# A change to a kernel

A Trainium2 kernel in Tile for eight cores. Each change is traced through the code before it is run; then its result is given, and at the end why.

## The inputs

From the reference program:

~~~python
D_MODEL = 1024
BATCH = 1
SEQ = 1024
DEPTH = 1
CTX_LEN = 256
GRID_W = 64
A_CHUNK = 2 * GRID_W
A_WIDTH = D_MODEL
A_GROUPS = 8
A_GROUP_DIM = A_WIDTH // A_GROUPS
GLA_HEADS = 4
GLA_DK = D_MODEL // 2
GLA_DV = D_MODEL
GLA_HEAD_K = GLA_DK // GLA_HEADS
GLA_HEAD_V = GLA_DV // GLA_HEADS
GLA_GATE_RANK = 16
GLA_TAU = 16.0
GLA_CHUNK = 64
N_EXPERTS = 16
N_EXPERT_GROUPS = 4
EXPERTS_PER_GROUP = N_EXPERTS // N_EXPERT_GROUPS
TOP_K = 2
D_EXPERT = 3 * D_MODEL // 2
MOE_BLOCK = 128
EPS = 1e-6
IN_SIZES = (2 * A_WIDTH, GLA_DK, GLA_DK, GLA_DV, GLA_DV, GLA_GATE_RANK, GLA_GATE_RANK, 2 * D_MODEL)
IN_COLS = sum(IN_SIZES)
kernel_name = "hybrid_gmlp_gla_moe_diffusion_block"
_drawn_inputs = setup_float32
def setup_float32(seed: int = 0) -> dict:
    key = jax.random.key(0)
    ks = iter(jax.random.split(key, 32))
    nrm = lambda shape, std: jax.random.normal(next(ks), shape, jnp.float32) * std
    L = DEPTH
    return {
        "x": nrm((BATCH, SEQ, D_MODEL), 1.0),
        "c": nrm((BATCH, D_MODEL), 1.0),
        "ctx": nrm((BATCH, CTX_LEN, D_MODEL), 1.0),
        "c_ctx": nrm((D_MODEL,), 1.0),
        "w_mod": nrm((L, D_MODEL, 6 * D_MODEL), 0.5 * D_MODEL ** -0.5),
        "b_mod": nrm((L, 6 * D_MODEL), 0.01),
        "g_norm1": 1.0 + nrm((L, D_MODEL), 0.01),
        "g_norm2": 1.0 + nrm((L, D_MODEL), 0.01),
        "w_in": nrm((L, D_MODEL, IN_COLS), D_MODEL ** -0.5),
        "w_gate2": nrm((L, 2, GLA_GATE_RANK, GLA_DK), GLA_GATE_RANK ** -0.5),
        "b_gate2": nrm((L, 2, GLA_DK), 0.1),
        "gla_norm_g": 1.0 + nrm((L, GLA_DV), 0.01),
        "sgu_ln_g": 1.0 + nrm((L, A_WIDTH), 0.01),
        "sgu_ln_b": nrm((L, A_WIDTH), 0.01),
        "sgu_w": nrm((L, A_GROUPS, A_CHUNK, A_CHUNK), A_CHUNK ** -0.5),
        "sgu_b": 1.0 + nrm((L, A_GROUPS, A_CHUNK), 0.01),
        "w_branch_a": nrm((L, A_WIDTH, D_MODEL), A_WIDTH ** -0.5),
        "w_branch_b": nrm((L, GLA_DV, D_MODEL), GLA_DV ** -0.5),
        "b_branch": nrm((L, 2 * D_MODEL), 0.01),
        "w_out": nrm((L, D_MODEL, D_MODEL), D_MODEL ** -0.5),
        "w_router": nrm((D_MODEL, N_EXPERTS), D_MODEL ** -0.5),
        "b_router": nrm((N_EXPERTS,), 0.01),
        "w_exp_gate": nrm((L, N_EXPERTS, D_MODEL, D_EXPERT), D_MODEL ** -0.5),
        "w_exp_up": nrm((L, N_EXPERTS, D_MODEL, D_EXPERT), D_MODEL ** -0.5),
        "w_exp_down": nrm((L, N_EXPERTS, D_EXPERT, D_MODEL), D_EXPERT ** -0.5),
        "g_final": 1.0 + nrm((D_MODEL,), 0.01),
    }
def setup_float32(seed=0):
    import zlib
    import numpy as np
    out = dict(_drawn_inputs(seed))
    spreads = {}
    factors = {'ctx': 3.81,
     'c_ctx': 5.384,
     'g_norm1': 5.775,
     'g_norm2': 18.203,
     'b_gate2': 4.632,
     'gla_norm_g': 99.708,
     'sgu_ln_g': 94.17,
     'sgu_ln_b': 92.332,
     'sgu_b': 64.0,
     'b_branch': 28.855,
     'b_router': 33.769,
     'g_final': 168.021}
    for name, (base, spread) in spreads.items():
        noise = np.random.default_rng([zlib.crc32(name.encode()), seed]).standard_normal(out[name].shape)
        drawn = base * np.exp(spread * noise) if base else spread * noise
        out[name] = __import__('jax').numpy.asarray(drawn.astype(out[name].dtype))
    for name, factor in factors.items():
        out[name] = (out[name] * factor).astype(out[name].dtype)
    return out
def setup_inputs():
    return {k: jnp.asarray(v).astype(jnp.bfloat16) for k, v in setup_float32(0).items()}
~~~

## The kernel

This version passes the check below. Parts that the changes do not touch are left out, as marked.

~~~python
import math
from concourse import mybir
import concourse.bass as bass
from concourse.kernels.custom_comms.mesh import (
    tile_mesh_allgather_device,
    tile_mesh_alltoall_device,
)
BF = mybir.dt.bfloat16
F32 = mybir.dt.float32
I32 = mybir.dt.int32
U32 = mybir.dt.uint32
ALU = mybir.AluOpType
ACTF = mybir.ActivationFunctionType
AXL = mybir.AxisListType
AX = ("core_a", "core_b", "hbm")
RG = [list(range(8))]
EPS = 1e-6
CAP = 192
OV = 64
K = 1024
def input_shard_spec():
    return {
        "x": (None, AX, None),
        "ctx": (None, AX, None),
        "gla_norm_g": (None, AX),
        "w_exp_gate": (None, AX, None, None),
        "w_exp_up": (None, AX, None, None),
        "w_exp_down": (None, AX, None, None),
    }
def kernel(tc, ins, outs):
    nc = tc.nc
    V, S, G, T, SY = nc.vector, nc.scalar, nc.gpsimd, nc.tensor, nc.sync
# ... lines 33 to 35 left out
    dp = tc.tile_pool(name="dram", bufs=1, space=bass.MemoryType.DRAM)
    with sp as sp, bp as bp, pp as pp, dp as dp:
        cnt = [0]
        def small(shape, dt=F32, name=None):
            cnt[0] += 1
            return sp.tile(shape, dt, name=name or f"sm{cnt[0]}")
        def big(shape, dt, off, name):
            return bp.tile(shape, dt, offset=int(off * K), name=name)
        def ps(shape, dt=F32):
            cnt[0] += 1
            return pp.tile(shape, dt, name=f"ps{cnt[0]}", tag="ps")
        def rsqrt(out, src, eps=EPS, steps=3):
            shp = [src.shape[0], src.shape[1]]
            v, t = small(shp), small(shp)
            V.tensor_scalar(v[:], src, eps, None, op0=ALU.add)
            yi = out.bitcast(I32)
            V.tensor_scalar(yi, v[:].bitcast(I32), 1, None, op0=ALU.logical_shift_right)
            V.tensor_scalar(yi, yi, -1.0, float(0x5F3759DF), op0=ALU.mult, op1=ALU.add)
            V.tensor_scalar(v[:], v[:], -0.5, None, op0=ALU.mult)
            for _ in range(steps):
                V.tensor_tensor(t[:], out, out, op=ALU.mult)
                V.tensor_tensor(t[:], t[:], v[:], op=ALU.mult)
                V.scalar_tensor_tensor(out, t[:], 1.5, out, op0=ALU.add, op1=ALU.mult)
        def ag(out, in_, stream=None):
            tile_mesh_allgather_device(tc, out, in_, "R p f -> S p R f", replica_groups=RG, stream=stream)
        def split(hi, lo, src):
            S.copy(hi, src)
            V.tensor_tensor(lo, src, hi, op=ALU.subtract)
        def acc(out, pairs, first=True, last=True):
            n = len(pairs)
            for i, (l, r) in enumerate(pairs):
                T.matmul(out, lhsT=l, rhs=r, start=(first and i == 0), stop=(last and i == n - 1))
# ... lines 68 to 70 left out
        hd = pid // 2
        warm = small([128, 3])
        V.memset(warm[:], 0.0)
        S.activation(warm[:, 2:3], warm[:, 2:3], ACTF.Exp)
        cvec = small([128, 2, 8], BF)
        SY.dma_start(out=cvec[:, 0], in_=ins["c"][0].rearrange("(p k) -> p k", k=8))
# ... lines 77 to 79 left out
        S.dma_start(out=rows[0:8], in_=ins["g_norm1"][0].rearrange("(r p) -> r p", p=128))
# ... lines 81 to 86 left out
        S.dma_start(out=xt[:], in_=ins["x"][0])
        S.dma_start(out=ct[:], in_=ins["ctx"][0])
        S.dma_start(out=rows[8:16], in_=ins["g_norm2"][0].rearrange("(r p) -> r p", p=128))
        S.dma_start(out=rows[16:24], in_=ins["g_final"].rearrange("(r p) -> r p", p=128))
        S.dma_start(out=rows[32:33], in_=ins["gla_norm_g"][0].rearrange("(r p) -> r p", p=128))
# ... lines 92 to 102 left out
        def wcols(dst, c0):
            SY.dma_start(out=dst, in_=wi[:, :, bass.ds(c0, 128)])
        wcols(winK[:], hd * 128 + 2560)
        wcols(winVV[:, 0], pid * 128 + 3072)
        def load_mod2():
            for m in range(2, 6):
                SY.dma_start(out=wmod[:, m], in_=wm[:, :, bass.ds(pid * 128 + 1024 * m, 128)])
# ... lines 110 to 117 left out
        G.affine_select(out=ident[:], in_=ones[:], pattern=[[1, 128]], compare_op=ALU.is_equal, fill=0.0, base=0, channel_multiplier=-1)
# ... lines 119 to 123 left out
        G.affine_select(out=mask[:, 0], in_=ones[:], pattern=[[1, 128]], compare_op=ALU.is_ge, fill=0.0, base=0, channel_multiplier=-1)
        G.memset(mask[0:64, 0, 64:128], 0.0)
        G.affine_select(out=mask[:, 1], in_=ones[:], pattern=[[-1, 128]], compare_op=ALU.is_ge, fill=0.0, base=0, channel_multiplier=1)
        G.memset(mask[64:128, 1, 0:64], 0.0)
        tri = small([128, 128], BF, "tri")
        G.affine_select(out=tri[:], in_=ones[:], pattern=[[1, 128]], compare_op=ALU.is_ge, fill=0.0, base=-1, channel_multiplier=-1)
# ... lines 130 to 156 left out
        th = small([128, 2, 8])
        S.activation(th[:], cvec[:], ACTF.Exp, scale=-1.0)
        V.tensor_scalar(th[:], th[:], 1.0, None, op0=ALU.add)
        V.reciprocal(th[:], th[:])
# ... lines 161 to 169 left out
        def modpart(m0, m1):
            n = m1 - m0
            pm = ps([128, n, 4])
            for m in range(m0, m1):
                for k in range(8):
                    T.matmul(pm[:, m - m0], lhsT=wmod[:, m, k], rhs=sc[:, k], start=(k == 0), stop=(k == 7))
            mine = small([128, n, 2], F32)
            V.tensor_tensor(mine[:], pm[:, :, 0:2], vec[:, 24 + m0 : 24 + m1].unsqueeze(2).broadcast_to([128, n, 2]), op=ALU.add)
            V.tensor_tensor(mine[:], mine[:], pm[:, :, 2:4], op=ALU.add)
            mv_ = small([128, 8, n, 2], F32)
            ag(mv_[:].rearrange("p r a b -> p r (a b)"), mine[:].rearrange("p a b -> p (a b)"))
            return mv_
# ... lines 182 to 187 left out
        for (src, n, col) in own:
            S.activation(junk[:n], src[:], ACTF.Square, accum_out=ss[:n, col : col + 1])
        V.tensor_scalar(ss[:], ss[:], 1.0 / 1024, None, op0=ALU.mult)
        rr = small([128, 2])
# ... lines 192 to 206 left out
        A = small([128, 8, 2])
# ... lines 208 to 223 left out
        for k in range(8):
            S.activation(hsx[:, 0, k], xr[0][:, k], ACTF.Identity, scale=A[:, k, 0:1], bias=mod1[:, k, 0, 0:1])
        ag(hx_hi[:].rearrange("p r k t -> p r (k t)"), hsx[:, 0].rearrange("p k t -> p (k t)"), stream="b")
        for k in range(8):
            V.tensor_scalar(h32[:, k], xr[0][:, k], A[:, k, 0:1], mod1[:, k, 0, 0:1], op0=ALU.mult, op1=ALU.add)
        V.tensor_tensor(hsx[:, 1], h32[:], hsx[:, 0], op=ALU.subtract)
        KA = [(k, a) for k in range(8) for a in range(2)]
        plr = ps([32, 160])
        acc(plr[:, 0:128], [(wlr[:, k], hsx[:, a, k]) for k, a in KA])
        acc(plr[:, 128:160], [(wlr[:, k], hsc[:, k, a]) for k, a in KA])
        lro = small([64, 160], BF, "lro")
        V.tensor_copy(lro[0:32], plr[:])
# ... lines 236 to 239 left out
        C_U, C_R, C_GB, C_GA = winU, winB2[:, 0], winB2[:, 1], winB2[:, 2]
# ... lines 241 to 246 left out
        def wload(nm, off):
            w = big([128, 8, 1024], BF, off, nm)
            for j in range(4):
                SY.dma_start(
                    out=w[:, 2 * j : 2 * j + 2],
                    in_=ins[nm][0].rearrange("(k p) f -> p k f", p=128)[:, 2 * j : 2 * j + 2],
                )
            return w
        def eload(nm_, e, off):
            n = 12 if nm_ == "w_exp_down" else 8
            w = big([128, n, 12288 // n], BF, off, f"{nm_}{e}")
            src = ins[nm_][0, e].rearrange("(k p) f -> p k f", p=128)
            for j in range(0, n, 2):
                SY.dma_start(out=w[:, j : j + 2], in_=src[:, j : j + 2])
            return w
# ... lines 262 to 274 left out
        gate0 = eload("w_exp_gate", 0, 118)
        dn = {}
        def load_dn(e, i, off, n=4):
            w = big([128, n, 1024], BF, off, f"down{e}{i}")
            src = ins["w_exp_down"][0, e].rearrange("(k p) f -> p k f", p=128)
            for j in range(0, n, 2):
                SY.dma_start(out=w[:, j : j + 2], in_=src[:, 4 * i + j : 4 * i + j + 2])
            for j in range(n):
                dn[e, 4 * i + j] = w[:, j]
        qT = big([128, 1024], F32, 60, "qT")
        kT = big([128, 1280], F32, 64, "kT")
# ... lines 286 to 289 left out
        def half(a, h, k):
            return hT[a][:, 4 * h : 4 * h + 4, k]
        for a2 in range(2):
            V.tensor_copy(hTc[:, :, a2].rearrange("p k r t -> p r k t"), hcx[:, :, :, a2])
        pkc = ps([128, 256])
        acc(pkc[:], [(winK[:, k], hTc[:, k, a2].rearrange("p r t -> p (r t)")) for k, a2 in KA])
        S.copy(kT[:, 0:256], pkc[:])
        for j in range(2):
            p = ps([128, 128])
            acc(p[:], [(hTc[:, k, a, 4 * j : 4 * j + 4].rearrange("p r t -> p (r t)"), winVV[:, 0, k]) for k, a in KA])
            S.copy(v[:, j], p[:])
        pkq = [ps([128, 512]) for _ in range(4)]
        for a in range(2):
            for i, p in enumerate(pkq):
                pass
                acc(p[:], [((winK, winQ)[i // 2][:, k], half(a, i % 2, k)) for k in range(8)], first=(a == 0), last=(a == 1))
        for i, p in enumerate(pkq):
            if i < 2:
# ... lines 308 to 314 left out
        for d in range(2):
            bg = vec[:, 33 + d : 34 + d]
            for j, (t0, n) in enumerate(((0, 256), (256, 512), (768, 512))):
                p = ps([128, 512])
                rhs = lrA[:, :, 128:160] if j == 0 else lrA[:, 4 * j - 4 : 4 * j, 0:128]
                T.matmul(p[:, :n], lhsT=wg2[:, d], rhs=rhs, start=True, stop=True)
                S.activation(a0[:, d, t0 : t0 + n], p[:, :n], ACTF.Abs, bias=bg)
                V.tensor_scalar(zm[:, d, t0 : t0 + n], p[:, :n], bg, 0.0, op0=ALU.add, op1=ALU.min)
        S.activation(a0[:], a0[:], ACTF.Exp, scale=-1.0)
        for d in range(2):
            S.activation(a0[:, d], a0[:, d], ACTF.Ln, bias=1.0)
        b = big([128, 2, 1280], F32, 74, "b")
        for d in range(2):
# ... lines 328 to 336 left out
        for d in range(2):
            last = 63 if d == 0 else 0
            S.activation(dl[:, d], b[:, d].rearrange("p (n c) -> p n c", c=64)[:, :, last], ACTF.Exp, scale=1.0 / 16)
            S.activation(ki[:, d], b[:, d], ACTF.Exp, scale=-1.0 / 16)
            S.activation(qi[:, d], b[:, d, 256:], ACTF.Exp, scale=1.0 / 16, bias=qb[:])
            V.tensor_tensor(ki[:, d], kT[:], ki[:, d], op=ALU.mult)
            V.tensor_tensor(qi[:, d], qT[:], qi[:, d], op=ALU.mult)
# ... lines 344 to 349 left out
        for r in range(8):
            p = ps([128, 256])
            acc(p[:], [(hT[a][:, r, k], winVV[:, :, k]) for k, a in KA])
            S.copy(v[:, 2 + r], p[:, 0:128])
            S.copy(sndA[:, r, 0:128], p[:, 128:256])
        S.activation(sndA[:, :, 0:128], sndA[:, :, 0:128], ACTF.Gelu_apprx_tanh)
        def cproj(c0, h):
            p = ps([128, 512])
            acc(p[:], [(c0[:, k], half(a, h, k)) for k, a in KA])
            return p
        hb = small([128, 3], F32, "hb")
        V.tensor_scalar(hb[:], vec[:, 30:33], 0.5, None, op0=ALU.mult)
        def gate(gi, c0, h):
            p = cproj(c0, h)
            S.activation(
                sndB[:, 4 * h : 4 * h + 4, 128 * gi : 128 + 128 * gi],
                p[:].rearrange("p (r t) -> p r t", t=128),
                ACTF.Tanh,
                scale=0.5,
                bias=hb[:, gi : gi + 1],
            )
        def rproj(h):
            p = cproj(C_R, h)
            tr = big([128, 512], F32, 32 + 2 * h, f"tr{h}")
            S.activation(tr[:], p[:], ACTF.Tanh, scale=0.5)
            V.scalar_tensor_tensor(tr[:], tr[:], 1.0, p[:], op0=ALU.add, op1=ALU.mult)
            V.tensor_scalar(
                sndB[:, 4 * h : 4 * h + 4, 256:384], tr[:].rearrange("p (r t) -> p r t", t=128), hb[:, 2:3], None, op0=ALU.mult
            )
        mod2 = modpart(2, 6)
        def md(seg, k):
            return mod2[:, k, seg - 2, 0:1]
        for h in range(2):
            p = cproj(C_U, h)
            S.activation(sndA[:, 4 * h : 4 * h + 4, 128:256], p[:].rearrange("p (r t) -> p r t", t=128), ACTF.Gelu_apprx_tanh)
        rcvA = big([128, 8, 256], F32, 158, "rcvA")
        tile_mesh_alltoall_device(tc, rcvA[:], sndA[:], replica_groups=RG, stream="b")
# ... lines 387 to 411 left out
        def state(d, i):
            return st[d][:, i - 1] if i < 4 else Sb[d][:, order[d][i] - 4]
        def steps(g):
            for d in range(2):
                kvp = [ps([128, 2, 128]) for _ in range(2)]
                todo = range(4 * g, min(4 * g + 4, 19))
                for i in todo:
                    c = order[d][i]
                    pr = slice(64 * (c % 2), 64 * (c % 2) + 64)
                    T.matmul(kvp[c % 2][:, i % 4 // 2], lhsT=ksT[pr, d, c // 2], rhs=v[pr, c // 2], start=True, stop=True)
                for i in todo:
# ... lines 423 to 437 left out
        gate(0, C_GA, 0)
        vgt = rcvA[:, :, 0:128]
        bst = small([128, 2, 6])
        mv = small([128, 2])
        for i in range(2):
            V.bn_stats(bst[:, i], vgt[:, 4 * i : 4 * i + 4])
        V.bn_aggr(mv[:], bst[:].rearrange("p a b -> p (a b)"))
        rs = small([128, 1])
        rsqrt(rs[:], mv[:, 1:2])
        V.tensor_scalar(vgt, vgt, mv[:, 0:1], rs[:], op0=ALU.subtract, op1=ALU.mult)
        V.tensor_tensor(vgt, vgt, lng[:].rearrange("p (a b) -> p a b", b=128), op=ALU.mult)
        V.tensor_tensor(vgt, vgt, lnb[:].rearrange("p (a b) -> p a b", b=128), op=ALU.add)
        vnh = big([128, 2, 8, 128], BF, 32, "vnh")
        split(vnh[:, 0], vnh[:, 1], vgt)
        wrf = small([128, 8, 16], F32)
        V.tensor_copy(wrf[:], wr[:])
        pcb = ps([1, 16])
        for k in range(8):
            T.matmul(pcb[:], lhsT=md(3, k), rhs=wrf[:, k], start=(k == 0), stop=(k == 7))
        cbr = small([1, 16])
        V.tensor_tensor(cbr[:], pcb[:], br[:], op=ALU.add)
        pcb2 = ps([128, 16])
        T.matmul(pcb2[:], lhsT=ones_f[0:1], rhs=cbr[:], start=True, stop=True)
        cb = small([128, 16])
        V.tensor_copy(cb[:], pcb2[:])
        g1h = small([128, 8])
        V.tensor_scalar(g1h[:], mod2[:, :, 0, 0], 0.5, None, op0=ALU.mult)
        A2 = small([128, 8])
        V.scalar_tensor_tensor(A2[:], mod2[:, :, 2, 0], 1.0, vec[:, 8:16], op0=ALU.add, op1=ALU.mult)
        order_sp.__exit__(None, None, None)
        order_pe = tc.manual_schedule(engines={mybir.EngineType.SP, mybir.EngineType.PE})
        order_pe.__enter__()
        osnd = big([128, 8, 128], F32, 74, "osnd")
        for j in range(2):
            p = ps([128, 4, 128])
            for i in range(4):
                r = 4 * j + i
                T.matmul(p[:, i], lhsT=v[:, 2 + r], rhs=att[:, 0, r], start=True, stop=False)
                for d in range(2):
                    for hh in range(2):
                        c = 2 * r + hh
                        T.matmul(
                            p[:, i, 64 * hh : 64 * hh + 64],
                            lhsT=Sb[d][:, c],
                            rhs=qi[:, d, 64 * c : 64 * c + 64],
                            start=False,
                            stop=False,
                            skip_group_check=True,
                        )
                T.matmul(p[:, i], lhsT=v[:, 2 + r], rhs=att[:, 1, r], start=False, stop=True)
            S.copy(osnd[:, 4 * j : 4 * j + 4], p[:])
        orc = big([128, 8, 128], F32, 78, "orc")
        tile_mesh_alltoall_device(tc, orc[:], osnd[:], replica_groups=RG, stream="c")
        gate(0, C_GA, 1)
        rcvB = big([128, 8, 384], F32, 0, "rcvB")
        tile_mesh_alltoall_device(tc, rcvB[:], sndB[:], replica_groups=RG, stream="b")
        GA_, GB_, SR_ = slice(0, 128), slice(128, 256), slice(256, 384)
        wab.append(wload("w_branch_b", 44))
        wab.append(wload("w_out", 20))
        AT = big([128, 2, 8, 128], BF, 36, "AT")
        for j in range(2):
            jj = slice(4 * j, 4 * j + 4)
            p = ps([128, 4, 128])
            for i in range(4):
                g = 4 * j + i
                acc(p[:, i], [(vnh[:, 0, g], sgT[:, g]), (vnh[:, 1, g], sgT[:, g]), (ones[0:1, :], sgb[:, g])])
            u = rcvA[:, jj, 128:256]
            V.tensor_tensor(u, p[:], u, op=ALU.mult)
            split(AT[:, 0, jj], AT[:, 1, jj], u)
        osq = big([128, 8, 128], F32, 64, "osq")
        V.tensor_tensor(osq[:], orc[:], orc[:], op=ALU.mult)
        po = ps([128, 4])
        for h in range(4):
            acc(po[:, h : h + 1], [(osq[:, 2 * h + j], o256[:]) for j in range(2)])
        ro = small([128, 4])
        rsqrt(ro[:], po[:])
        dgo = big([128, 4, 128], F32, 72, "dgo")
        for h in range(4):
            V.tensor_scalar(dgo[:, h], ident_f[:], ro[:, h : h + 1], None, op0=ALU.mult)
        def lin(w, src, j):
            p = ps([128, 4, 128])
            for i in range(4):
                d = 4 * j + i
                acc(p[:, i], [(w[:, k, 128 * d : 128 * d + 128], src[:, a, k]) for k, a in KA])
            return p
        gat = big([128, 8, 128], F32, 60, "gat")
        ya = [lin(wab[0], AT, 0)]
        prb = ps([128, 4, 128])
        T.matmul(prb[:], lhsT=ones_f[:], rhs=dgo[:], start=True, stop=True)
        ya.append(lin(wab[0], AT, 1))
        BT32 = big([128, 8, 128], F32, 68, "BT32")
        V.tensor_tensor(BT32[:], orc[:], rcvB[:, :, SR_], op=ALU.mult)
        for j in range(2):
            V.tensor_tensor(BT32[:, j::2], BT32[:, j::2], prb[:], op=ALU.mult)
        BT = big([128, 2, 8, 128], BF, 82, "BT")
        split(BT[:, 0], BT[:, 1], BT32[:])
        for j in range(2):
            jj = slice(4 * j, 4 * j + 4)
            V.scalar_tensor_tensor(gat[:, jj], rcvB[:, jj, GA_], 1.0, ya[j][:], op0=ALU.add, op1=ALU.mult)
        S.activation(warm[:, 0:1], gat[:, 7, 0:1], ACTF.Exp, scale=0.0)
        yb = [lin(wab[1], BT, j) for j in range(2)]
        up0 = eload("w_exp_up", 0, 142)
        load_dn(0, 1, 174)
        load_dn(1, 0, 48)
        GT32 = big([128, 8, 128], F32, 86, "GT32")
        GT = big([128, 2, 8, 128], BF, 90, "GT")
        for j in range(2):
            jj = slice(4 * j, 4 * j + 4)
            V.scalar_tensor_tensor(GT32[:, jj], rcvB[:, jj, GB_], 1.0, yb[j][:], op0=ALU.add, op1=ALU.mult)
            V.tensor_tensor(GT32[:, jj], gat[:, jj], GT32[:, jj], op=ALU.add)
            split(GT[:, 0, jj], GT[:, 1, jj], GT32[:, jj])
        first = [ps([128, 128]) for _ in range(4)]
        for kh in range(2):
            for d in range(4):
                acc(
                    first[d][:],
                    [(wab[2][:, k, 128 * d : 128 * d + 128], GT[:, a, k]) for a in range(2) for k in range(4 * kh, 4 * kh + 4)],
                    first=(kh == 0),
                    last=(kh == 1),
                )
        second = [ps([128, 128]) for _ in range(4)]
        for d in range(4):
            acc(second[d][:], [(wab[2][:, k, 512 + 128 * d : 640 + 128 * d], GT[:, a, k]) for k, a in KA])
        yo = [p[:] for p in first + second]
        x1 = small([128, 8, 128], F32, "x1")
        sq = big([128, 8, 128], BF, 102, "sq")
        hA = big([128, 8, 128], F32, 94, "hA")
        hi = big([128, 8, 128], BF, 98, "hi")
        lo = big([128, 8, 128], BF, 100, "lo")
        for j in range(2):
            jj = slice(4 * j, 4 * j + 4)
            for k in range(4 * j, 4 * j + 4):
                V.scalar_tensor_tensor(x1[:, k], yo[k], g1h[:, k : k + 1], xT[:, k], op0=ALU.mult, op1=ALU.add)
            for k in range(4 * j, 4 * j + 4, 2):
                S.activation(sq[:, k : k + 2], x1[:, k : k + 2], ACTF.Square)
            for k in range(4 * j, 4 * j + 4):
                V.tensor_scalar(hA[:, k], x1[:, k], A2[:, k : k + 1], None, op0=ALU.mult)
            split(hi[:, jj], lo[:, jj], hA[:, jj])
        pr2, pl, ph = ps([128, 1]), ps([128, 16]), ps([128, 8, 128], BF)
        for j in range(2):
            kk = range(4 * j, 4 * j + 4)
            acc(pr2[:], [(sq[:, k], o1024[:]) for k in kk], first=(j == 0), last=(j == 1))
            acc(pl[:], [((hi, lo)[a][:, k], wr[:, k]) for a in range(2) for k in kk], first=(j == 0), last=(j == 1))
            for k in kk:
                T.transpose(ph[:, k], hi[:, k], ident[:])
        r2 = small([128, 1])
        rsqrt(r2[:], pr2[:], steps=2)
        ag_s = big([128, 1024], BF, 56, "ag_s")
        S.activation(ag_s[:], ph[:].rearrange("p a b -> p (a b)"), ACTF.Copy, scale=r2[:])
        h2d = dp.tile([1024, 1024], BF, name="h2d")
        tile_mesh_allgather_device(tc, h2d[:, 0:512], ag_s[:, 0:512], "R p f -> S (R p) f", replica_groups=RG, stream="b")
        lg = small([128, 16])
        V.scalar_tensor_tensor(lg[:], pl[:], r2[:], cb[:], op0=ALU.mult, op1=ALU.add)
        nm = small([128, 1])
        V.tensor_reduce(nm[:], lg[:], axis=AXL.X, op=ALU.max, negate=True)
        pr_ = small([128, 4, 4])
        S.activation(pr_[:].rearrange("p a b -> p (a b)"), lg[:], ACTF.Exp, bias=nm[:])
        pairs = small([128, 4, 6])
        V.tensor_tensor(pairs[:, :, 0:3], pr_[:, :, 0:3], pr_[:, :, 1:4], op=ALU.add)
        V.tensor_tensor(pairs[:, :, 3:5], pr_[:, :, 0:2], pr_[:, :, 2:4], op=ALU.add)
        V.tensor_tensor(pairs[:, :, 5:6], pr_[:, :, 0:1], pr_[:, :, 3:4], op=ALU.add)
        gs = small([128, 8])
        G.memset(gs[:], -1.0)
        V.tensor_reduce(gs[:, 0:4], pairs[:], axis=AXL.X, op=ALU.max)
        gm, gi_ = small([128, 8]), small([128, 8], U32)
        V.max(gm[:], gs[:])
        V.max_index(gi_[:], gm[:], gs[:])
        gf = small([128, 1])
        V.tensor_copy(gf[:], gi_[:, 0:1])
        gneg = small([128, 4])
        V.tensor_scalar(gneg[:], io16[:, 0:4], gf[:], -3.0, op0=ALU.not_equal, op1=ALU.mult)
        pmk = small([128, 4, 4])
        V.tensor_tensor(pmk[:], pr_[:], gneg[:].unsqueeze(2).broadcast_to([128, 4, 4]), op=ALU.add)
        pf = pmk[:].rearrange("p a b -> p (a b)")
        pay = small([128, 16], U32, "pay")
        V.max(pay[:, 0:8].bitcast(F32), pf)
        V.max_index(pay[:, 8:16], pay[:, 0:8].bitcast(F32), pf)
        pall = small([128, 8, 16], U32, "pall")
        ag(pall[:], pay[:], stream="c")
        tile_mesh_allgather_device(tc, h2d[:, 512:1024], ag_s[:, 512:1024], "R p f -> S (R p) f", replica_groups=RG, stream="b")
        eq = small([128, 2, 8, 2], F32, "eq")
        for i in range(2):
            V.tensor_tensor(
                eq[:, i], pall[:, :, 8 + i : 9 + i].broadcast_to([128, 8, 2]), eid[:].unsqueeze(1).broadcast_to([128, 8, 2]), op=ALU.is_equal
            )
        M = Mp[:, 7:15]
        V.tensor_tensor(M, eq[:, 0], eq[:, 1], op=ALU.add)
        prk = ps([128, 8, 2])
        T.matmul(prk[:], lhsT=tri[:], rhs=M, start=True, stop=False)
        for j in range(1, 8):
            T.matmul(prk[:], lhsT=ones[:], rhs=Mp[:, 7 - j : 15 - j], start=False, stop=(j == 7))
        pc = ps([128, 8, 2])
        T.matmul(pc[:], lhsT=ones[:], rhs=M, start=True, stop=True)
        rk = small([128, 8, 2], F32, "rk")
        V.scalar_tensor_tensor(rk[:], prk[:], 1.0, M, op0=ALU.add, op1=ALU.mult)
        V.tensor_scalar(rk[:], rk[:], -1.0, None, op0=ALU.add)
        P_ = big([128, 8, 2, CAP], BF, 72, "P_")
        PT = big([128, 3, 1024], BF, 80, "PT")
        xs = big([128, 3, 1024], BF, 0, "xs")
        hh = big([128, 2, 12, 256], BF, 86, "hh")
        main = (slice(0, 128), slice(128, 256))
        shared = (slice(128, 256), slice(0, 128))
        G.memset(hh[:, 0, :, 192:256], 0.0)
        G.memset(hh[:, 1, :, 0:64], 0.0)
        pieces = ((0, 4), (4, 2), (6, 2))
        ys = [big([128, 8, n, 128], BF, 98 + 2 * k0, f"ys{k0}") for k0, n in pieces]
        sh2 = mod2[:, :, 1, 0]
        def gather(p, xrow):
            pc_, ix = small([128, 2]), small([128, 1], I32)
            V.tensor_copy(pc_[:], p[:])
            V.scalar_tensor_tensor(ix[:], pc_[:, 1:2], 128.0, pc_[:, 0:1], op0=ALU.mult, op1=ALU.add)
            G.indirect_dma_start(
                out=xrow, out_offset=None, in_=h2d[:, :], in_offset=bass.IndirectOffsetOnAxis(ap=ix[:, 0:1], axis=0)
            )
        def slotsum(parts, rhs):
            p = ps([128, 2])
            for sl, lh, e in parts:
                for r in range(8):
                    T.matmul(p[sl], lhsT=lh(r), rhs=rhs(r, e), start=(r == 0), stop=(r == 7))
            return p
        def tok(r, e):
            return prc[:, r]
        def wt(r, e):
            return whl[:, r, e]
        swt = small([128, 4], F32, "swt")
        blocks = [[(slice(0, 128), lambda r, e=e: P_[:, r, e, 0:128], e)] for e in range(2)]
        blocks.append([(slice(64 * e, 64 * e + 64), lambda r, e=e: P_[:, r, e, 128:192], e) for e in range(2)])
        for r in range(8):
            V.tensor_scalar(P_[:, r, 0], iota[:], rk[:, r, 0:1], None, op0=ALU.is_equal)
        gather(slotsum(blocks[0], tok), xs[:, 0])
        for r in range(8):
            V.tensor_scalar(P_[:, r, 1], iota[:], rk[:, r, 1:2], None, op0=ALU.is_equal)
        gather(slotsum(blocks[2], tok), xs[:, 2])
        gather(slotsum(blocks[1], tok), xs[:, 1])
        whl = small([128, 8, 2, 2], BF, "whl")
        tv = pall[:].bitcast(F32)
        wsum, wn, we = small([128, 8]), small([128, 8, 2]), small([128, 2, 8, 2])
        V.tensor_tensor(wsum[:], tv[:, :, 0], tv[:, :, 1], op=ALU.add)
        V.reciprocal(wsum[:], wsum[:])
        V.tensor_tensor(wn[:], tv[:, :, 0:2], wsum[:].unsqueeze(2).broadcast_to([128, 8, 2]), op=ALU.mult)
        for i in range(2):
            V.tensor_tensor(we[:, i], eq[:, i], wn[:, :, i : i + 1].broadcast_to([128, 8, 2]), op=ALU.mult)
        V.tensor_tensor(we[:, 0], we[:, 0], we[:, 1], op=ALU.add)
        V.tensor_copy(whl[:, :, :, 0], we[:, 0])
        V.tensor_tensor(whl[:, :, :, 1], we[:, 0], whl[:, :, :, 0], op=ALU.subtract)
        for i in range(3):
            V.tensor_reduce(swt[:, i : i + 1], slotsum(blocks[i], wt)[:], axis=AXL.X, op=ALU.add)
        cn, cm = small([128, 2]), small([128, 1])
        V.tensor_reduce(cn[:], pc[:].rearrange("p r e -> p e r"), axis=AXL.X, op=ALU.add)
        V.tensor_tensor(cm[:], cn[:, 0:1], cn[:, 1:2], op=ALU.max)
        nxi = small([128, 2], I32, "nxi")
        V.tensor_scalar(nxi[:, 0:1], cm[:], CAP + 0.5, None, op0=ALU.is_gt)
        for j in range(3):
            G.memset(ys[j][:], 0.0)
        def transposed(dst, p):
            V.tensor_tensor(dst, p, sh2.unsqueeze(2).broadcast_to([128, 8, p.shape[2]]), op=ALU.add)
        def pt_block(dst, get):
            p = ps([128, 8, 128], BF)
            for r in range(8):
                for (sl, src) in get(r):
                    T.transpose(p[sl, r], src, ident[:])
            S.copy(dst, p[:].rearrange("p a b -> p (a b)"))
        for sb in range(2):
            pt_block(PT[:, sb], lambda r: [(slice(0, 128), P_[:, r, sb, 0:128])])
        pt_block(PT[:, 2], lambda r: [(slice(64 * e, 64 * e + 64), P_[:, r, e, 128:192]) for e in range(2)])
        xg = big([128, 8, 2, 256], BF, 72, "xg")
        for sb in (0, 2, 1):
            p = ps([128, 8, 128], BF)
            for d in range(8):
                T.transpose(p[:, d], xs[:, sb, 128 * d : 128 * d + 128], ident[:])
            if sb < 2:
                transposed(xg[:, :, sb, main[sb]], p[:])
            else:
                transposed(xg[:, :, 0, 128:192], p[:, :, 0:64])
                transposed(xg[:, :, 1, 64:128], p[:, :, 64:128])
        gate1 = eload("w_exp_gate", 1, 0)
        up1 = eload("w_exp_up", 1, 24)
        load_dn(1, 1, 56, 8)
        wexp = [(gate0, up0), (gate1, up1)]
        def gate_up(e, src, n, dst):
            for f in range(12):
                p = ps([128, 2, n])
                for i in range(2):
                    w = wexp[e][i]
                    for k in range(8):
                        T.matmul(p[:, i], lhsT=w[:, k, 128 * f : 128 * f + 128], rhs=src(k), start=(k == 0), stop=(k == 7))
                S.activation(dst(f), p[:, 0], ACTF.Silu)
                V.tensor_tensor(dst(f), dst(f), p[:, 1], op=ALU.mult)
        big_cap = nc.values_load(nxi[0:1, 0:1], min_val=0, max_val=1)
        for arm in tc.Switch(big_cap, 2, "cap"):
            if arm == 0:
                gate_up(0, lambda k: xg[:, k, 0, 0:192], CAP, lambda f: hh[:, 0, f, 0:192])
                gate_up(1, lambda k: xg[:, k, 1, 64:256], CAP, lambda f: hh[:, 1, f, 64:256])
                continue
            sp_, cap, colr = small([128, 1]), small([128, 2]), small([128, 8, 2], F32)
            V.tensor_scalar(sp_[:], cn[:, 0:1], -128.0, 0.0, op0=ALU.add, op1=ALU.max)
            V.tensor_scalar(sp_[:], sp_[:], 128.0, None, op0=ALU.min)
            V.tensor_scalar(cap[:, 0:1], sp_[:], 128.0, None, op0=ALU.add)
            V.tensor_scalar(cap[:, 1:2], sp_[:], -1.0, 256.0, op0=ALU.mult, op1=ALU.add)
            V.tensor_scalar(colr[:], rk[:], 127.5, -1024.0, op0=ALU.is_lt, op1=ALU.mult)
            V.scalar_tensor_tensor(colr[:], rk[:], -128.0, colr[:], op0=ALU.add, op1=ALU.add)
            V.tensor_scalar(colr[:, :, 1], colr[:, :, 1], sp_[:], None, op0=ALU.add)
            P2 = big([128, 8, 128], BF, 114, "P2")
            xs2 = big([128, 1024], BF, 116, "xs2")
            for r in range(8):
                V.tensor_scalar(P2[:, r], iota[:, 0:128], colr[:, r, 0:1], None, op0=ALU.is_equal)
                V.scalar_tensor_tensor(P2[:, r], iota[:, 0:128], colr[:, r, 1:2], P2[:, r], op0=ALU.is_equal, op1=ALU.add)
            gather(slotsum([(slice(0, 128), lambda r: P2[:, r], 0)], tok), xs2[:])
            pw4 = ps([128, 2, 2])
            for r in range(8):
                T.matmul(pw4[:], lhsT=P2[:, r], rhs=whl[:, r], start=(r == 0), stop=(r == 7))
            w2, own, mk = small([128, 2]), small([128, 1]), mask
            V.tensor_reduce(w2[:], pw4[:], axis=AXL.X, op=ALU.add)
            V.tensor_tensor(own[:], pcol[:], sp_[:], op=ALU.is_lt)
            V.tensor_tensor(w2[:, 0:1], w2[:, 0:1], w2[:, 1:2], op=ALU.subtract)
            V.scalar_tensor_tensor(swt[:, 2:3], w2[:, 0:1], own[:], w2[:, 1:2], op0=ALU.mult, op1=ALU.add)
            V.tensor_scalar(mk[:, 0], iota[:, 0:128], sp_[:], None, op0=ALU.is_lt)
            V.tensor_scalar(mk[:, 1], iota[:, 0:128], sp_[:], None, op0=ALU.is_ge)
            pt_block(PT[:, 2], lambda r: [(slice(0, 128), P2[:, r])])
            p = ps([128, 8, 128], BF)
            for d in range(8):
                T.transpose(p[:, d], xs2[:, 128 * d : 128 * d + 128], ident[:])
            for e in range(2):
                xsh = xg[:, :, e, shared[e]]
                transposed(xsh, p[:])
                V.tensor_tensor(xsh, xsh, mk[:, e : e + 1].broadcast_to([128, 8, 128]), op=ALU.mult)
            for e in range(2):
                gate_up(e, lambda k: xg[:, k, e], 256, lambda f: hh[:, e, f])
            ex, gt, nxf = small([128, 2]), small([128, 2, 16]), small([128, 2])
            V.tensor_tensor(ex[:], cn[:], cap[:], op=ALU.subtract)
            for e in range(2):
                V.tensor_scalar(gt[:, e], thr[:], ex[:, e : e + 1], None, op0=ALU.is_lt)
            V.tensor_reduce(nxf[:], gt[:], axis=AXL.X, op=ALU.add)
            V.tensor_tensor(nxi[:, 1:2], nxf[:, 0:1], nxf[:, 1:2], op=ALU.max)
            V.tensor_scalar(cap[:], cap[:], -float(OV), None, op0=ALU.add)
            V.tensor_tensor(rk[:], rk[:], cap[:].unsqueeze(1).broadcast_to([128, 8, 2]), op=ALU.subtract)
            nx = nc.values_load(nxi[0:1, 1:2], min_val=0, max_val=14)
            with tc.If(nx > 0):
                with tc.For_i(0, nx, 1):
                    fl = xg[:].rearrange("p a b c -> p (a b c)")
                    Po = fl[:, 0:1024].rearrange("p (r e c) -> p r e c", r=8, e=2)
                    PTo, xso = fl[:, 1024:2048], fl[:, 2048:3072]
                    xgo = fl[:, 3072:4096].rearrange("p (k e c) -> p k e c", k=8, e=2)
                    hho = big([128, 2, 12, OV], BF, 114, "hho")
                    V.tensor_scalar(rk[:], rk[:], -float(OV), None, op0=ALU.add)
                    for r in range(8):
                        for e in range(2):
                            V.tensor_scalar(Po[:, r, e], iota[:, 0:OV], rk[:, r, e : e + 1], None, op0=ALU.is_equal)
                    ob = [(slice(64 * e, 64 * e + 64), lambda r, e=e: Po[:, r, e], e) for e in range(2)]
                    gather(slotsum(ob, tok), xso)
                    V.tensor_reduce(swt[:, 3:4], slotsum(ob, wt)[:], axis=AXL.X, op=ALU.add)
                    pt_block(PTo, lambda r: [(slice(64 * e, 64 * e + 64), Po[:, r, e]) for e in range(2)])
                    p = ps([128, 8, 128], BF)
                    for d in range(8):
                        T.transpose(p[:, d], xso[:, 128 * d : 128 * d + 128], ident[:])
                    for e in range(2):
                        transposed(xgo[:, :, e], p[:, :, 64 * e : 64 * e + 64])
                    for e in range(2):
                        gate_up(e, lambda k: xgo[:, k, e], OV, lambda f: hho[:, e, f])
                    for j, (k0, n) in enumerate(pieces):
                        cs_ = slice(128 * k0, 128 * (k0 + n))
                        p = ps([128, 128 * n])
                        for e in range(2):
                            acc(p[64 * e : 64 * e + 64], [(hho[:, e, f], dn[e, f][:, cs_]) for f in range(12)])
                        V.tensor_scalar(xso[:, cs_], p[:], swt[:, 3:4], None, op0=ALU.mult)
                        for d in range(n):
                            for th_ in range(2):
                                p = ps([128, 512])
                                dd = k0 + d
                                T.matmul(p[:], lhsT=xso[:, 128 * dd : 128 * dd + 128], rhs=PTo[:, 512 * th_ : 512 * th_ + 512], start=True, stop=True)
                                ysl = ys[j][:, 4 * th_ : 4 * th_ + 4, d]
                                V.scalar_tensor_tensor(ysl, p[:].rearrange("p (r t) -> p r t", t=128), md(5, dd), ysl, op0=ALU.mult, op1=ALU.add)
        gfb = big([128, 1024], BF, 142, "gfb")
        SY.dma_start(out=gfb[:], in_=ins["g_final"].rearrange("(a d) -> a d", a=1).broadcast_to([128, 1024]))
        yx = big([128, 3, 1024], BF, 72, "yx")
        yr = [big([128, 8, n, 128], BF, 118 + 2 * k0, f"yr{k0}") for k0, n in pieces]
        def down(j):
            k0, n = pieces[j]
            cs_ = slice(128 * k0, 128 * (k0 + n))
            for e in range(2):
                p = ps([128, 128 * n])
                acc(p[:], [(hh[:, e, f, main[e]], dn[e, f][:, cs_]) for f in range(12)])
                V.tensor_scalar(yx[:, e, cs_], p[:], swt[:, e : e + 1], None, op0=ALU.mult)
            p = ps([128, 128 * n])
            acc(p[:], [(hh[:, e, f, shared[e]], dn[e, f][:, cs_]) for e in range(2) for f in range(12)])
            V.tensor_scalar(yx[:, 2, cs_], p[:], swt[:, 2:3], None, op0=ALU.mult)
        def combine(j):
            k0, n = pieces[j]
            for d in range(n):
                for th_ in range(2):
                    p = ps([128, 512])
                    dd = k0 + d
                    acc(p[:], [(yx[:, sb, 128 * dd : 128 * dd + 128], PT[:, sb, 512 * th_ : 512 * th_ + 512]) for sb in range(3)])
                    ysl = ys[j][:, 4 * th_ : 4 * th_ + 4, d]
                    V.scalar_tensor_tensor(ysl, p[:].rearrange("p (r t) -> p r t", t=128), md(5, dd), ysl, op0=ALU.mult, op1=ALU.add)
            tile_mesh_alltoall_device(
                tc, yr[j][:].rearrange("p r k t -> p r (k t)"), ys[j][:].rearrange("p r k t -> p r (k t)"), replica_groups=RG, stream="bcd"[j]
            )
        def gather_x1(j):
            k0, n = pieces[j]
            p = ps([128, 128 * n])
            for i in range(n):
                T.matmul(p[:, 128 * i : 128 * i + 128], lhsT=x1[:, k0 + i], rhs=ident_f[:], start=(i == 0), stop=False, skip_group_check=True)
            return p
        def gather_sum(j, p):
            k0, n = pieces[j]
            for i in range(n):
                for r in range(8):
                    T.matmul(p[:, 128 * i : 128 * i + 128], lhsT=yr[j][:, r, i], rhs=ident[:], start=False, stop=False, skip_group_check=True)
            T.matmul(p[:], lhsT=ones[0:1, :], rhs=zrow[:, 0 : 128 * n], start=False, stop=True, skip_group_check=True)
            S.activation(junk2[:, 0 : 128 * n], p[:], ACTF.Square, accum_out=ssf[:, j : j + 1])
        zrow = big([1, 512], BF, 138, "zrow")
        G.memset(zrow[:], 0.0)
        junk2 = big([128, 512], F32, 134, "junk2")
        ssf = small([128, 3])
        down(0)
        combine(0)
        down(1)
        combine(1)
        down(2)
        x2 = [gather_x1(j) for j in range(3)]
        combine(2)
        S.activation(warm[:, 1:2], hh[:, 1, 11, 0:1], ACTF.Sqrt, scale=0.0, bias=1.0)
        for j in range(3):
            gather_sum(j, x2[j])
        r3 = small([128, 1])
        V.tensor_reduce(r3[:], ssf[:], axis=AXL.X, op=ALU.add)
        S.activation(r3[:], r3[:], ACTF.Sqrt, scale=1.0 / 1024, bias=epsb[:])
        V.reciprocal(r3[:], r3[:])
        ov = outs[0][0].rearrange("(r p) d -> p r d", p=128)
        for j in range(2):
            oo = big([128, 512], BF, 136 + j, f"oo{j}")
            for (k0, n), p in zip(pieces, x2):
                if k0 // 4 == j:
                    c = 128 * k0
                    V.scalar_tensor_tensor(
                        oo[:, c - 512 * j : c - 512 * j + 128 * n], p[:], r3[:], gfb[:, c : c + 128 * n], op0=ALU.mult, op1=ALU.mult
                    )
            oall = big([128, 8, 512], BF, 144 + 8 * j, f"oall{j}")
            ag(oall[:], oo[:], stream="bc"[j])
            SY.dma_start(out=ov[:, :, 512 * j : 512 * j + 512], in_=oall[:])
        order_pe.__exit__(None, None, None)
~~~

## The check

Each version is built for the chip and then run in the instruction-level simulator with its race detector on. The run must end, and the outputs must be finite and agree with the reference within bounds. A version can fail by a data race, a semaphore race, a deadlock, NaN or inf, wrong values, a read of memory that it has not written, or a refusal by the build. The simulator fills memory that was never written with NaN and refuses most reads of bytes that still belong to an earlier tile. Tile gives a tile its slot at its first write; tiles of one tag take their slots in the order in which the code first writes them, while other ready work may be reordered; a deadlock over slots is found when the kernel is built. The race detector takes semaphore waits and drains, with what follows from them, as order. Queue order serves between TensorE's matmuls and transposes, except in the row-tile case below; on another engine it does not order a compute instruction's write after an earlier compute instruction's read, whatever the distance. It also counts as data races, when nothing orders them, two engines on one PSUM bank and 32-partition quadrant, reads included; two matmuls from different row tiles of one tiling mode into one bank and quadrant; and two Pool instructions in which different Q7 cores both read or both write the same 16 partitions, the cores being counted from each operand's start partition. A wait on an engine's compute instruction covers its earlier compute instructions. Most reads of SBUF or PSUM bytes last written under another tensor's name are refused, padding included.

## Change 1, to the kernel above

~~~diff
--- before.py
+++ after.py
@@ -637,8 +637,6 @@
         hh = big([128, 2, 12, 256], BF, 86, "hh")
         main = (slice(0, 128), slice(128, 256))
         shared = (slice(128, 256), slice(0, 128))
-        G.memset(hh[:, 0, :, 192:256], 0.0)
-        G.memset(hh[:, 1, :, 0:64], 0.0)
         pieces = ((0, 4), (4, 2), (6, 2))
         ys = [big([128, 8, n, 128], BF, 98 + 2 * k0, f"ys{k0}") for k0, n in pieces]
         sh2 = mod2[:, :, 1, 0]
@@ -723,11 +721,19 @@
                         T.matmul(p[:, i], lhsT=w[:, k, 128 * f : 128 * f + 128], rhs=src(k), start=(k == 0), stop=(k == 7))
                 S.activation(dst(f), p[:, 0], ACTF.Silu)
                 V.tensor_tensor(dst(f), dst(f), p[:, 1], op=ALU.mult)
+        yx = xg[:].rearrange("p a b c -> p (a b c)")[:, 0:3072].rearrange("p (b d) -> p b d", b=3)
         big_cap = nc.values_load(nxi[0:1, 0:1], min_val=0, max_val=1)
         for arm in tc.Switch(big_cap, 2, "cap"):
             if arm == 0:
                 gate_up(0, lambda k: xg[:, k, 0, 0:192], CAP, lambda f: hh[:, 0, f, 0:192])
                 gate_up(1, lambda k: xg[:, k, 1, 64:256], CAP, lambda f: hh[:, 1, f, 64:256])
+                for j in range(2):
+                    p = ps([128, 512])
+                    cs_ = slice(512 * j, 512 * j + 512)
+                    for f in range(12):
+                        T.matmul(p[0:64], lhsT=hh[:, 0, f, 128:192], rhs=dn[0, f][:, cs_], start=(f == 0), stop=(f == 11))
+                        T.matmul(p[64:128], lhsT=hh[:, 1, f, 64:128], rhs=dn[1, f][:, cs_], start=(f == 0), stop=(f == 11))
+                    V.tensor_scalar(yx[:, 2, cs_], p[:], swt[:, 2:3], None, op0=ALU.mult)
                 continue
             sp_, cap, colr = small([128, 1]), small([128, 2]), small([128, 8, 2], F32)
             V.tensor_scalar(sp_[:], cn[:, 0:1], -128.0, 0.0, op0=ALU.add, op1=ALU.max)
@@ -807,9 +813,13 @@
                                 T.matmul(p[:], lhsT=xso[:, 128 * dd : 128 * dd + 128], rhs=PTo[:, 512 * th_ : 512 * th_ + 512], start=True, stop=True)
                                 ysl = ys[j][:, 4 * th_ : 4 * th_ + 4, d]
                                 V.scalar_tensor_tensor(ysl, p[:].rearrange("p (r t) -> p r t", t=128), md(5, dd), ysl, op0=ALU.mult, op1=ALU.add)
+            for j in range(2):
+                p = ps([128, 512])
+                cs_ = slice(512 * j, 512 * j + 512)
+                acc(p[:], [(hh[:, e, f, shared[e]], dn[e, f][:, cs_]) for e in range(2) for f in range(12)])
+                V.tensor_scalar(yx[:, 2, cs_], p[:], swt[:, 2:3], None, op0=ALU.mult)
         gfb = big([128, 1024], BF, 142, "gfb")
         SY.dma_start(out=gfb[:], in_=ins["g_final"].rearrange("(a d) -> a d", a=1).broadcast_to([128, 1024]))
-        yx = big([128, 3, 1024], BF, 72, "yx")
         yr = [big([128, 8, n, 128], BF, 118 + 2 * k0, f"yr{k0}") for k0, n in pieces]
         def down(j):
             k0, n = pieces[j]
@@ -818,9 +828,6 @@
                 p = ps([128, 128 * n])
                 acc(p[:], [(hh[:, e, f, main[e]], dn[e, f][:, cs_]) for f in range(12)])
                 V.tensor_scalar(yx[:, e, cs_], p[:], swt[:, e : e + 1], None, op0=ALU.mult)
-            p = ps([128, 128 * n])
-            acc(p[:], [(hh[:, e, f, shared[e]], dn[e, f][:, cs_]) for e in range(2) for f in range(12)])
-            V.tensor_scalar(yx[:, 2, cs_], p[:], swt[:, 2:3], None, op0=ALU.mult)
         def combine(j):
             k0, n = pieces[j]
             for d in range(n):
~~~

### Trace

1. Hunks, in order.
 - Hunk 1 removes two Pool memsets: `hh[:, 0, :, 192:256]` and `hh[:, 1, :, 0:64]`.
 - Hunk 2a makes `yx` a view of the first 3072 elements per partition of `xg`.
 - Hunk 2b adds to arm 0 two PSUM tiles of tag "ps", 48 matmuls into `p[0:64]` and `p[64:128]`, and two VectorE writes of `yx[:, 2, cs_]`.
 - Hunk 3a adds the shared-block product at the end of the other arm, over `shared[e]`.
 - Hunk 3b drops the separate tile `yx` at offset 72.
 - Hunk 4 drops the shared-block product from `down`.

2. Hunk 2a: layout. `xg` is [128, 8, 2, 256] in bf16, which is 4096 elements or 8 KiB, at 72 to 80 KiB. `yx[:, 2]` is elements 2048 to 3071, which is `xg[:, 4:6]`. `PT` starts at 80 KiB, so nothing overlaps it. The old `yx` covered 72 to 78 KiB, so the bytes are the same but now belong to `xg`. Every later read of `yx` in `combine` is of bytes written under that same name.

3. Can the write of `yx[:, 2]` clobber `xg` while it is still needed? In arm 0 both `gate_up` calls precede it, and all their matmuls are earlier on TensorE. The VectorE write waits for `p`, whose matmuls come later in that queue, and matmuls complete in program order by the Trainium skill (TensorE). In the other arm, `Po`, `PTo`, `xso` and `xgo` are views of `xg` used within the loop, and the new product follows the loop. Tile tracks the accesses on one tile, so this closes.

4. Hunk 2b: values. Block 2 puts expert 0's slots 128 to 191 on partitions 0 to 63 and expert 1's on 64 to 127. `transposed(xg[:, :, 0, 128:192], ...)` and `transposed(xg[:, :, 1, 64:128], ...)` carry them on. The new left operands `hh[:, 0, f, 128:192]` and `hh[:, 1, f, 64:128]` are 64 columns each, giving output partitions 0 to 63 and 64 to 127. `swt[:, 2:3]` has the same partition layout. The old sum added zero columns in the other half, so the numbers match.

5. Hunk 2b: the interleaved groups share a bank. At f = 0 the two matmuls start on quadrants 0 and 1, then 2 and 3. At f = 5 neither clears bits. At f = 11 both stop. The Trainium skill's PSUM page says that a first matmul clears bits only on the quadrants it writes, and that groups in different quadrants of one bank are independent. Both operands span 128 partitions, so these are different column tiles with the same rows, and that pair may share a bank. Width 512 in fp32 is exactly one 2 KiB bank. The accumulation stands.

6. Are all `dn[e, f]` loaded by then? No `load_dn` is printed after the Switch; the last, `load_dn(1, 1, 56, 8)`, stands before `gate_up`. Some loads for expert 0 are in lines left out, but the printed code after them already uses every f of both experts. The reads move earlier in program order, but still behind the loads.

7. Hunk 3a: `gate_up(e, lambda k: xg[:, k, e], 256, lambda f: hh[:, e, f])` writes all 256 columns for both experts, so `hh[:, 0, f, 128:256]` and `hh[:, 1, f, 0:128]` are whole. `swt[:, 2:3]` was rewritten earlier in that arm. Operands are legal: PSUM in, SBUF out on VectorE.

8. Hunk 1: who now writes the pad columns in arm 0? `lambda f: hh[:, 0, f, 0:192]` and `lambda f: hh[:, 1, f, 64:256]` leave `hh[:, 0, :, 192:256]` and `hh[:, 1, :, 0:64]` unwritten. Do any reads still reach them?
 - `down` with `main[0]` = 0:128 and `main[1]` = 128:256: covered.
 - The new arm 0 product, columns 128:192 and 64:128: covered.
 - `gather_sum` and `combine`: neither reads `hh`.
 - `S.activation(warm[:, 1:2], hh[:, 1, 11, 0:1], ACTF.Sqrt, scale=0.0, bias=1.0)`: this is expert 1, f = 11, column 0, inside 0:64.

9. That last read stands after the Switch, so it runs for either arm. Its byte offset in `hh` is (12 + 11) × 256 × 2 = 11776, or 97.5 KiB with the base at 86. The last printed tile over that byte is `hA`, fp32, at 94 to 98 KiB. In the old code the second memset had written this byte under the name `hh`. In the new code, after arm 0, it still holds data of `hA`. `scale=0.0` does not avoid the read of the operand; the check refuses most reads of bytes last written under another name.

10. Does arm 0 run? `nxi[:, 0:1]` is 1 only when the larger of a core's two expert counts exceeds 192.5. There are 1024 × 2 = 2048 assignments over 16 experts, a mean of 128 each. For all eight cores to take the other arm, eight experts would need at least 193 each, 1544 of 2048, leaving 63 on average to their partners. Arithmetic does not exclude that, but the router bias of standard deviation about 0.34 makes it very improbable. `CAP = 192` also names the ordinary path. At least one core should meet the stale byte.

11. Weighing. The aliasing, accumulation groups and partition layout all close. The removed memset had one remaining reader, the table-warming Sqrt on `hh[:, 1, 11, 0:1]`. On any core taking arm 0 that read hits bytes still of an earlier tile on every schedule, before the final outputs. The forecast is a refused read of another tile's bytes.

Verdict before the run: it reads memory that it has not written, or goes out of bounds (chance of passing: 4 in 100).

### Result

The version read memory that it had not written, or went out of bounds.

~~~text
concourse.bass_interp.WorkerFailure: Worker process crashed during simulation: 1 (exit code 1), 2 (exit code 1), 3 (exit code 1), 4 (exit code 1), 5 (exit code 1), 6 (exit code 1), 7 (exit code 1), 8 (exit code 1)
Worker 1 raised RuntimeError: Attempt to read data for sbuf tensor hh_1898 (id: 157) accessed memory that's potentially conflicting with
- hA_1754 (line 43, id: 133)
(The other workers' errors are in this exception's `raised`, and on stderr.)
~~~

## Trying a fix

Steps 8 and 9 found this fault. The message's `hh_1898` is the Sqrt's operand `hh[:, 1, 11, 0:1]`, and `hA_1754` is the tile at 94 to 98 KiB whose bytes remain. The operand must be a column that both arms write; 64 is one.

~~~diff
--- before.py
+++ after.py
@@ -865,5 +865,5 @@
         x2 = [gather_x1(j) for j in range(3)]
         combine(2)
-        S.activation(warm[:, 1:2], hh[:, 1, 11, 0:1], ACTF.Sqrt, scale=0.0, bias=1.0)
+        S.activation(warm[:, 1:2], hh[:, 1, 11, 64:65], ACTF.Sqrt, scale=0.0, bias=1.0)
         for j in range(3):
             gather_sum(j, x2[j])
~~~

Arm 0 writes columns 64 to 255 of expert 1 and the other arm writes all 256, so column 64 is fresh under `hh` on either path, and the Sqrt still follows the last Silu. Every other printed read of `hh` stays in written columns. No space or count changes. The remaining risk is a fault hidden by the early stop, in the interleaved groups of arm 0 or in `yx` as a view of `xg`; both closed in the trace. Chance of passing: 89 in 100.

The patched version passed the check.

The run confirms that with column 64 as the operand the refused read is gone and nothing behind it fails; it does not show the other arm at work, and the patched version was not run on a chip. The patch cures the fault: the Sqrt now reads an element that both arms write. It gives up nothing of the change and adds no wait beyond the operand's own. Restoring the second memset would also mend it, at the price of part of hunk 1.

## Why change 1 failed

The deciding rule is given by the check: most reads of bytes last written under another tensor's name are refused, padding included. Before change 1 the memset of `hh[:, 1, :, 0:64]` wrote the byte that the Sqrt reads, whichever arm ran.

On a chip the operand is multiplied by `scale=0.0` and the result in `warm[:, 1:2]` has no printed reader, so outputs would not change by the printed code: only the checker objects (not run).

The trace in hindsight. Steps 8 and 9 decided it, and they hold. Step 6 leaned partly on left-out loads of `dn`; step 10 inferred by likelihood that arm 0 runs, and the refused read supports that, since the other arm writes all 256 columns. The patched version's pass settles, for the check, the doubts of steps 3 to 6 where arm 0 runs: the `yx` view over `xg`, the groups on half of a bank's partitions and the product moved into that arm. Nothing shown says that any core took the other arm, so step 7 and the other-arm part of step 3 rest on the code alone.

To carry over. When a memset of padding is removed because the main computation no longer uses it, search for every other read of that padding, including dummy reads with `scale=0.0` made only for order or table warming.
